# A change to a kernel

A Trainium2 kernel in raw Bass. Each change is traced through the code before it is run; then its result is given, and at the end why.

## The inputs

From the reference program:

~~~python
D_MODEL = 1024
BATCH = 1
SEQ = 512
DEPTH = 1
MIX_WIDTH = D_MODEL
HEAD_DIM = 64
NSA_HEADS = 8
NSA_KV_GROUPS = 2
HEADS_PER_GROUP = NSA_HEADS // NSA_KV_GROUPS
NSA_WIDTH = NSA_HEADS * HEAD_DIM
KV_WIDTH = NSA_KV_GROUPS * HEAD_DIM
CONV_WIDTH = MIX_WIDTH - NSA_WIDTH
CONV_GROUPS = CONV_WIDTH // HEAD_DIM
CONV_K = 3
CMP_STRIDE = 16
CMP_BLOCK = 2 * CMP_STRIDE
CMP_HIDDEN = 128
SLC_BLOCK = 64
SLC_TOPK = 8
WINDOW = 256
Q_BLOCK = 64
FORCE_BONUS = 1.0e4
N_BUCKETS = 32
MAX_DISTANCE = 128
MEM_HEADS = 4
MEM_HEAD_DIM = 64
MEM_WIDTH = MEM_HEADS * MEM_HEAD_DIM
MEM_LEN = 256
FFN_HIDDEN = -(-8 * D_MODEL // (3 * 256)) * 256
RMS_EPS = 1e-6
NEG_INF = -1e30
IN_SIZES = (NSA_WIDTH,) + (KV_WIDTH,) * 6 + (3 * NSA_HEADS,) + (CONV_WIDTH,) * 3
IN_WIDTH = sum(IN_SIZES)
IN_SPLITS = tuple(int(s) for s in np.cumsum(IN_SIZES)[:-1])
CHUNK = 64
LEFT_CHUNKS = 8
A_HEADS = 8
A_HEAD_DIM = 64
A_WIDTH = A_HEADS * A_HEAD_DIM
REL_CLIP = 128
B_HEADS = 4
B_HEAD_DIM = 128
def setup_inputs(seed=0):
    out = dict(first_inputs(seed))
    for name, value in second_inputs(seed + 1).items():
        if name != "x":
            out[name + "_2"] = value
    return out
def setup_inputs(seed=0):
    import zlib
    import numpy as np
    out = dict(_drawn_inputs(seed))
    spreads = {}
    factors = {'b_ada_2': 6.157,
     'norm1_g_2': 8.0,
     'conv_w_2': 4.907,
     'conv_b_2': 64.0,
     'b_igate_2': 64.0,
     'b_fgate_2': 5.329,
     'rel_bias_2': 8.0,
     'mlstm_norm_g_2': 22.005,
     'norm2_g_2': 8.0,
     'final_g_2': 7.875}
    for name, (base, spread) in spreads.items():
        noise = np.random.default_rng([zlib.crc32(name.encode()), seed]).standard_normal(out[name].shape)
        drawn = base * np.exp(spread * noise) if base else spread * noise
        out[name] = __import__('jax').numpy.asarray(drawn.astype(out[name].dtype))
    for name, factor in factors.items():
        out[name] = (out[name] * factor).astype(out[name].dtype)
    return out
~~~

## The kernel

This version passes the check below. Parts that the changes do not touch are left out, as marked.

~~~python
from contextlib import ExitStack
import math
import numpy as np
import concourse.bass as bass
from concourse import mybir
F32 = mybir.dt.float32
F32R = mybir.dt.float32r
U32 = mybir.dt.uint32
ALU = mybir.AluOpType
ACT = mybir.ActivationFunctionType
AX = mybir.AxisListType
P = 128
T = 512
NT = T // P
D = 1024
KD = D // P
NH, HD = 8, 64
# ... lines 18 to 20 left out
FH = 2816
KF = FH // P
# ... lines 23 to 25 left out
PH = 8
# ... lines 27 to 31 left out
ND = NT - 1
NC = 112
GT = 16
# ... lines 35 to 40 stand in the diff
PS = 4
EPS = 1e-6
BIG = 1e30
# ... lines 44 to 56 left out
C_ID, C_ONE, C_IOTA, C_SEL, C_TRI, C_ROW = 0, 128, 256, 384, 896, 1024
# ... lines 58 to 76 left out
def token_tiles(w):
    return w.reshape(4, 2, P, 512).transpose(0, 2, 1, 3).reshape(4, P, 1024)
def weight_stream(i):
    w_in = i["w_in"][0]
    heads = np.concatenate([np.r_[h * HD:(h + 1) * HD, (h + 4) * HD:(h + 5) * HD] for h in range(4)])
# ... lines 82 to 94 stand in the diff
    out.append(tile_k(i["mem_wq"][0]))
    out.append(tile_k(i["mem_wo"][0]).reshape(2, 4, P, 256).transpose(0, 2, 1, 3).reshape(2, P, 1024))
    wg, wu = tile_k(i["ffn_wg"][0]), tile_k(i["ffn_wu"][0])
# ... lines 98 to 118 left out
    rows = i["peer_u_2"][0].reshape(P, P, D).transpose(1, 0, 2)
    keys = i["peer_sub_keys_2"][0].reshape(2, 8, P, P).transpose(0, 3, 1, 2).reshape(2, P, 1024)
    out += [u, v, rows, keys]
# ... lines 122 to 128 stand in the diff
    return np.where(n < 16, n, np.minimum(large, 31))
def spread(table, index, keep):
    out = np.full((table.shape[0],) + index.shape, -BIG, np.float32)
# ... lines 132 to 155 left out
    return np.concatenate([a[n] for n in SMALL], axis=1)
def build(nc, weights, x_in, mem_in, smalls_in, consts_in, sel_in, win_in, cmp_in, band_in, out):
    ctx = ExitStack()
    with ctx:
        def sb(name, shape, dt=F32):
# ... lines 161 to 172 left out
        sq = sb("sq", [P, 2, T])
        rms = sb("rms", [P, T])
        full = sb("full", [P, T])
        rstd = sb("rstd", [P, T])
# ... lines 177 to 198 left out
        qk = at(3500, 8, T)
        vtok = at(7596, NT, 408)
        conv = at(9232, 12, T)
        o_tok = at(15376, NT, T)
        bias_sel = at(17424, NH, T)
        bias_win = at(21520, NH, 384)
        bias_cmp = at(24592, NH, NT, 32)
        hid = at(25616, 2, 2, 32)
        gsig = at(25904, NT, 24)
# ... lines 208 to 216 left out
        h_split = split("h_split", h_base, 0, 2, KD, T)
        conv_split = split("conv_split", arena_base, 9232, 4, 3, T)
# ... lines 219 to 287 left out
        bank = [ctx.enter_context(nc.psum_tensor(f"bank{n}", [P, T], F32)) for n in range(6)]
        wide = ctx.enter_context(nc.psum_tensor("bank6_and_7", [P, 2 * T], F32))
# ... lines 290 to 294 left out
        rowmask = const[:, C_ROW:C_ROW + 1]
        def sm(name, k=0, n=1, rows=P):
            a = SMALL[name][0] + k
            return small[0:rows, a:a + n]
# ... lines 299 to 312 left out
        bias_negated = sem("bias_negated")
        sq_ready = sem("square_ready")
        sq_summed = sem("square_summed")
        rms_ready = sem("rms_ready")
        normed = sem("normed")
        proj_done = sem("proj_done")
        evac_act = sem("evacuated_by_act")
# ... lines 320 to 340 left out
        gates_sig = sem("gates_sigmoid")
        conv_ready = sem("conv_ready")
        cmp_hidden = sem("cmp_hidden")
        cmp_pe_ready = sem("cmp_pe_ready")
        cmp_gelu = sem("cmp_gelu")
# ... lines 346 to 348 left out
        cmp_done = sem("cmp_done")
# ... lines 350 to 401 left out
        act_stored = [sem(f"act_stored{n}") for n in range(2)]
        act_loaded = [sem(f"act_loaded{n}") for n in range(AS)]
        weighed_ready = sem("weighed_ready")
# ... lines 405 to 411 stand in the diff
                ("va", "A" * 4, "2345"), ("vb", "A" * 4, "2345"), ("branch", "AVVA" * KD, "0123"),
                ("w_out2", "V" * 8, "01"), ("pq", "A" * 16, "01")]
        last_tile = {"vtok": lambda n: 3, "mv": lambda n: 1, "mo": lambda n: n // 4, "wd": lambda n: 3 * n + 2,
                     "va": lambda n: 3, "vb": lambda n: 3, "branch": lambda n: n // 4 * 3 + (0, 1, 1, 2)[n % 4]}
        first, takers, bank_of, tile_of, tiles_ = {}, "", [], [], 0
# ... lines 417 to 422 left out
        assert tiles_ == KINDS.count("S")
        def taken(j):
            who = takers[j]
            if who == "F":
                return full_ready, split_base["ff"] + takers[:j + 1].count(who)
            return (evac_act if who == "A" else evac_dve), takers[:j + 1].count(who)
# ... lines 429 to 446 left out
        U_WIN, U_SEL, U_MEM, U_BAND = 0, 32, 64, 80
        G_WIN, G_CMP, G_SEL, G_MEM, G_BAND, GROUPS = 0, 4, 8, 12, 16, 20
        S_BANK = (0, 1, 6, 7)
        def nsa_unit(i):
            return i // NH, (i % NH) // 2 + 4 * (i % 2)
        def win_blocks(i):
            return min(i // NH + 1, 3)
        def causal_blocks(i):
            return i // NH + 1
        def wait(eng, semaphore, value):
            if not isinstance(value, int) or value > 0:
                eng.wait_ge(semaphore, value)
# ... lines 459 to 492 left out
        def _(sp):
# ... lines 494 to 536 left out
                    tile(NE + e + RING)
            for k in range(KD):
                sp.wait_ge(normed, plain_norms[10] + k + 1)
                sp.dma_start(out[k], hT[:, k, :]).then_inc(out_stored, 16)
# ... lines 541 to 550 stand in the diff
                if k > 1:
                    pool.wait_ge(sq_summed, n - 1)
                else:
                    pool.wait_ge(rms_ready, idx)
                    pool.wait_ge(low_ready, splits_before(idx))
                    pool.wait_ge(normed, plain_norms[idx])
                before = sq[:, (n - 1) % 2, :] if k == 1 else rms[:, :]
                nc.gpsimd.tensor_tensor(rms[:, :], before, sq[:, n % 2, :], ALU.add).then_inc(sq_summed, 1)
            count = 0
# ... lines 560 to 568 stand in the diff
                                        w_split[:, (count - 1) % 2, 0, :], ALU.subtract).then_inc(w_ready, 1)
                for idx, name in POOLED.items():
                    for k in range(1, KD):
# ... lines 572 to 579 left out
            def gather(j):
# ... lines 581 to 584 left out
                nc.gpsimd.indirect_dma_start(gathered_rows[:, j % GR, :], None, expert_rows,
                                             bass.IndirectOffsetOnAxis(ap=pick, axis=0)).then_inc(gathered[j % GR], 16)
# ... lines 587 to 595 left out
        def _(act_e):
            a = nc.scalar
            def link(ins, n=[0]):
                n[0] += 1
                ins.then_inc(act_chain, 1)
                act_e.wait_ge(act_chain, n[0])
# ... lines 602 to 606 left out
            def square(idx, k, src, free=T):
                n = norm_base[idx] + k
                if n >= 2:
                    act_e.wait_ge(sq_summed, n - 1)
                a.activation(sq[:, n % 2, 0:free], src(k), ACT.Square).then_inc(sq_ready, 1)
            def root(idx, width, free=T):
                act_e.wait_ge(sq_summed, norm_base[idx + 1])
                wait(act_e, normed, plain_norms[idx])
                wait(act_e, low_ready, splits_before(idx))
                a.activation(rms[:, 0:free], bank[7][:, 0:free], ACT.Sqrt, bias=eps[:, 0:1],
                             scale=1.0 / width).then_inc(rms_ready, 1)
            def norm(idx, src, width, free=T, ready=None):
                for k in range(NORMS[idx]):
                    if ready:
                        act_e.wait_ge(*ready(k))
                    square(idx, k, src, free)
                root(idx, width, free)
            def take_and_norm(idx, name, dst, between=None):
                for k in range(KD):
# ... lines 626 to 628 left out
                    act_e.wait_ge(*taken(first[name] + k))
# ... lines 630 to 633 left out
            def high(name, k, dst, free=T, shift=None):
                n = split_base[name] + k
                act_e.wait_ge(full_ready, n + 1)
                if shift is not None:
                    a.activation(dst, whole(n)[:, 0:free], ACT.Identity, bias=shift(k)).then_inc(high_ready, 1)
                    return
                a.activation(dst, whole(n)[:, 0:free], ACT.Copy).then_inc(high_ready, 1)
# ... lines 641 to 643 left out
            split_tiles = [n for n, kind in enumerate(KINDS) if kind == "S"]
            w_count = [0]
            def weight_high(j, ahead=1):
                upto = tile_of[j] + 1
                if ahead and upto < len(split_tiles) and split_tiles[upto] <= split_tiles[upto - 1] + 4:
                    upto += 1
                while w_count[0] < min(upto, len(split_tiles)):
                    s = w_count[0]
                    w_count[0] += 1
                    n = split_tiles[s]
                    act_e.wait_ge(tile_loaded[n % RING], 16 * (n // RING + 1))
                    if s >= 2:
                        act_e.wait_ge(w_used, s - 1)
                    a.activation(w_split[:, s % 2, 0, :], ring[:, n % RING, :], ACT.Copy).then_inc(w_high, 1)
            def take(j, dst, func=ACT.Copy, scale=1.0, m=P, n=T, bias=0.0):
                weight_high(j)
                act_e.wait_ge(proj_done, j + 1)
                return a.activation(dst, bank[bank_of[j]][0:m, 0:n], func, scale=scale, bias=bias).then_inc(evac_act, 1)
            def softmax(u0, units, blocks, col, after=None):
                for pair in range(units // 2 + 1):
                    for half in range(2):
                        i = 2 * pair + half
                        if i < units:
                            u, w = u0 + i, P * blocks(i)
                            act_e.wait_ge(logits_ready, u + 1)
                            a.activation(prob[:, u % 4, 0:w], prob[:, u % 4, 0:w], ACT.Exp, scale=-1.0,
                                         bias=least[:, col(i):col(i) + 1],
                                         accum_out=total[:, col(i):col(i) + 1]).then_inc(prob_ready, 1)
# ... lines 672 to 685 left out
            act_e.dma_start(bias_sel, sel_in.rearrange("p (a b) -> p a b", a=NH)).then_inc(bias_loaded, 16)
            act_e.dma_start(bias_win, win_in.rearrange("p (a b) -> p a b", a=NH)).then_inc(bias_loaded, 16)
            act_e.dma_start(bias_cmp, cmp_in.rearrange("p (a b c) -> p a b c", a=NH, b=NT)).then_inc(bias_loaded, 16)
            weight_high(0)
            highs(0, h_split)
# ... lines 691 to 716 stand in the diff
                a.activation(kcmp_diag[rows_, g, 0:NCMP], bank[2][rows_, 0:NCMP], ACT.Copy).then_inc(cmp_done, 1)
            for n in range(4):
# ... lines 719 to 727 stand in the diff
                a.activation(prob[:, t, 0:256], prob[:, t, 0:256], ACT.Exp, scale=-1.0).then_inc(cmp_prob, 1)
            for t in range(NT):
                act_e.wait_ge(cmp_turned, 2 + t)
                act_e.wait_ge(pv_done, U_SEL)
# ... lines 732 to 734 left out
                             ACT.Copy).then_inc(cmp_turned_out, 1)
            def square_rows(t):
                act_e.wait_ge(head_out, G_SEL + t + 1)
# ... lines 738 to 745 stand in the diff
            a.activation(o_mean[:, 1, :], o_mean[:, 0, :], ACT.Sqrt, bias=eps[:, 0:1],
                         scale=1.0 / 512).then_inc(o_rms, 1)
            act_e.dma_start(memT, mem_in.rearrange("k p m -> p k m")).then_inc(mem_loaded, 16)
            for c in range(4):
                act_e.wait_ge(o_turned, c + 1)
                a.activation(merged[:, 0, c, :], bank[(6, 7, 2, 3)[c]][:, :], ACT.Copy,
                             scale=sm("gn_nsa", c)).then_inc(o_high, 1)
# ... lines 753 to 776 left out
            a.activation(condT[:, :], sm("cond", 0, 8), ACT.Silu).then_inc(cond_ready, 1)
            for m in range(KF):
# ... lines 779 to 783 left out
                a.activation(ff_gate[:, m % 2, :], bank[bank_of[j]][:, :], ACT.Silu).then_inc(evac_act, 1)
# ... lines 785 to 789 left out
            act_e.dma_start(bias_band, band_in.rearrange("p (a b) -> p a b", a=NH)).then_inc(band_loaded, 16)
# ... lines 791 to 794 left out
            def conv2_silu(k):
                act_e.wait_ge(conv2_acc, k + 1)
                a.activation(cv2[:, k, :], conv_acc[:, k % 2, :], ACT.Silu,
                             bias=sm("conv_b2", k)).then_inc(conv2_ready, 1)
# ... lines 799 to 806 left out
            act_e.wait_ge(*taken(first["if"] + 1))
            link(a.activation(row_a, row_f, ACT.Abs))
            link(a.activation(row_a, row_a, ACT.Exp, scale=-1.0))
            a.activation(row_a, row_a, ACT.Ln, bias=eps[0:BH, 1:2]).then_inc(rows_ln, 1)
# ... lines 811 to 815 left out
            for t in range(NT):
# ... lines 817 to 819 left out
                a.activation(vb[:, t, :, 0:P], bank[bank_of[j]][:, :].rearrange("p (h d) -> p h d", h=BH),
                             ACT.Copy).then_inc(evac_act, 1)
# ... lines 822 to 851 left out
            a.activation(den[:, 16:32], den[:, 0:16], ACT.Sqrt, bias=eps[:, 0:1], scale=1.0 / P).then_inc(hb_rms, 1)
            weight_high(first["branch"])
            highs("yb", yb_split)
            for m in range(KD):
                j = first["branch"] + 4 * m
                for g in range(2):
# ... lines 858 to 861 left out
                    a.activation(gate_ab[:, g, :], bank[bank_of[jg]][:, :], ACT.Sigmoid).then_inc(evac_act, 1)
# ... lines 863 to 865 left out
            for k in range(KD):
                weight_high(first["w_out2"] + k)
                act_e.wait_ge(*taken(first["w_out2"] + k))
# ... lines 869 to 906 left out
            act_e.wait_ge(w_used, KINDS.count("S"))
# ... lines 908 to 944 left out
        def _(dve):
            v = nc.vector
            chain = [0]
            def link(ins):
                chain[0] += 1
                ins.then_inc(dve_chain, 1)
                dve.wait_ge(dve_chain, chain[0])
# ... lines 952 to 956 left out
            def value(name, k, make, free=T):
                n = split_base[name] + k
                wait(dve, low_ready, n - 1)
                make(k, whole(n)[:, 0:free]).then_inc(full_ready, 1)
            def low(name, k, dst, free=T, shift=None):
                n = split_base[name] + k
                dve.wait_ge(high_ready, n + 1)
                if shift is not None:
                    v.scalar_tensor_tensor(out=dst(1), in0=whole(n)[:, 0:free], scalar=shift(k), in1=dst(0),
                                           op0=ALU.add, op1=ALU.subtract).then_inc(low_ready, 1)
                    return
                v.tensor_tensor(dst(1), whole(n)[:, 0:free], dst(0), ALU.subtract).then_inc(low_ready, 1)
# ... lines 969 to 974 left out
            def norm(idx, src, dst, gain, free=T, shift=None, add=False):
                dve.wait_ge(rms_ready, idx + 1)
                link(v.reciprocal(rstd[:, 0:free], rms[:, 0:free]))
                if idx in split_base:
                    def one(k, out_):
                        return v.scalar_tensor_tensor(out=out_, in0=src(k), scalar=gain(k), in1=rstd[:, 0:free],
                                                      op0=ALU.mult, op1=ALU.mult)
                    split_all(idx, one, dst, free, shift)
                    return
                for k in range(NORMS[idx]):
                    one = v.scalar_tensor_tensor(out=src(k) if add else dst(k), in0=src(k), scalar=gain(k),
                                                 in1=rstd[:, 0:free], op0=ALU.mult, op1=ALU.mult)
                    if add:
                        link(one)
                        v.tensor_tensor(dst(k), dst(k), src(k), ALU.add).then_inc(normed, 1)
                    else:
                        one.then_inc(normed, 1)
            def leave(group, heads, col, where, gate=None, adds=None):
                o = bank[4 + group % 2][:, 0:heads * HD].rearrange("p (h d) -> p h d", h=heads)
                by = rrec[:, col:col + heads]
                link(v.reciprocal(by, total[:, col:col + heads]))
                if gate is not None:
                    by = rgate[:, col:col + heads]
                    link(v.tensor_tensor(by, rrec[:, col:col + heads], gate, ALU.mult))
                by = by.unsqueeze(2).to_broadcast([P, heads, HD])
# ... lines 1000 to 1010 stand in the diff
                            continue
                        u, w = u0 + i, P * blocks(i)
                        dve.wait_ge(qk_done, u + 1)
                        if u >= 4:
                            dve.wait_ge(prob_turned, u - 3)
                        x, s = prob[:, u % 4, 0:w], bank[S_BANK[u % 4]][:, 0:w]
                        if bias is None:
                            v.tensor_scalar(x, s, 0.0, 3.0e38, ALU.add, ALU.min,
                                            accum_out=least[:, col(i):col(i) + 1]).then_inc(logits_ready, 1)
                        else:
                            v.tensor_tensor_reduce(x, s, bias(i), 1.0, 3.0e38, ALU.add, ALU.min,
                                                   least[:, col(i):col(i) + 1]).then_inc(logits_ready, 1)
                    behind = 2 * (pair - 2)
                    if behind > 0 and behind % per == 0:
# ... lines 1025 to 1030 stand in the diff
            norm(0, lambda k: xT[:, k, :], lambda part, k: h_split[:, part, k, :], lambda k: sm("norm0", k))
            dve.wait_ge(*taken(first["qk"] + 5))
            for kv in range(2):
                for half in range(2):
                    one = v.tensor_tensor(placed[:, 2 * kv + half, :].rearrange("p (n j) -> p n j", j=16),
                                          qk[:, 4 + kv, :].rearrange("p (n j) -> p n j", j=16),
                                          sm("pe", 16 * half, 16).unsqueeze(1).to_broadcast([P, 32, 16]), ALU.add)
                    one.then_inc(cmp_pe_ready, 1)
            for j in range(4):
                cc, cx, cb = (conv[:, 3 * j + n, :] for n in range(3))
                y = conv_y[:, j % 2, :]
                sem_, val = taken(first["conv"] + 3 * j + 2)
                dve.wait_ge(sem_, val)
                link(v.tensor_tensor(cx, cc, cx, ALU.mult))
                link(v.tensor_scalar(y, cx, sm("conv_w", j), None, ALU.mult))
                for k in range(1, 3):
# ... lines 1047 to 1057 stand in the diff
            def win_bias(i):
                t, h = nsa_unit(i)
# ... lines 1060 to 1067 stand in the diff
                low_ = least[:, 64 + NH * t:64 + NH * t + NH]
                link(v.tensor_tensor(x, bank[S_BANK[t]][:, 0:256].rearrange("p (h n) -> p h n", h=NH),
                                     bias_cmp[:, :, t, :], ALU.add))
# ... lines 1071 to 1073 left out
            for t in range(NT):
                dve.wait_ge(cmp_prob, t + 1)
                link(v.tensor_reduce(total[:, 64 + NH * t:64 + NH * t + NH],
                                     prob[:, t, 0:256].rearrange("p (h n) -> p h n", h=NH), AX.X, ALU.add))
            for t in range(NT):
                dve.wait_ge(cmp_valued, t + 1)
# ... lines 1080 to 1086 stand in the diff
                v.tensor_scalar(o_tok[:, t, :], o_tok[:, t, :], o_mean[:, 0, t:t + 1], None,
                                ALU.mult).then_inc(o_normed, 1)
            for c in range(4):
                dve.wait_ge(o_high, c + 1)
                v.scalar_tensor_tensor(out=merged[:, 1, c, :], in0=bank[(6, 7, 2, 3)[c]][:, :],
                                       scalar=sm("gn_nsa", c), in1=merged[:, 0, c, :],
                                       op0=ALU.mult, op1=ALU.subtract).then_inc(o_low, 1)
# ... lines 1094 to 1123 left out
            def hidden_value(m, out_):
                j = first["ffn"] + 2 * m + 1
                dve.wait_ge(evac_act, taken(j - 1)[1])
# ... lines 1127 to 1148 left out
            for k in range(8):
                sem_, val = taken(first["cv2"] + k)
                dve.wait_ge(sem_, val)
# ... lines 1152 to 1155 left out
                for d in range(1, 4):
                    one = v.scalar_tensor_tensor(out=y[:, d:T], in0=u[:, 0:T - d],
# ... lines 1158 to 1161 left out
                    else:
                        one.then_inc(conv2_acc, 1)
# ... lines 1164 to 1174 left out
            for i in range(BH * NT + 1):
# ... lines 1176 to 1183 left out
                if i >= 1:
# ... lines 1185 to 1191 left out
                    v.scalar_tensor_tensor(out=wqk[:, h % 2, s, 0:w], in0=bank[n % 2][:, 0:w], scalar=scale,
                                           in1=wdec[:, n % 2, 0:w], op0=ALU.mult, op1=ALU.mult).then_inc(lqk_ready, 1)
                if i >= 1 and (i - 1) % NT == NT - 1:
                    h = (i - 1) // NT
                    dve.wait_ge(lpv_done, h + 1)
                    for t in range(NT):
# ... lines 1198 to 1203 left out
                        v.tensor_scalar(hb_tok[:, t, h * P:(h + 1) * P], o[:, 0:P], d, None,
                                        ALU.mult).then_inc(lnum_out, 1)
# ... lines 1206 to 1215 left out
            for n in range(16):
                t, h = divmod(n, BH)
                o = hb_tok[:, t, h * P:(h + 1) * P]
                v.tensor_scalar(o, o, den[:, n:n + 1], None, ALU.mult).then_inc(hb_ready, 1)
# ... lines 1220 to 1224 left out
            for m in range(KD):
                j = first["branch"] + 4 * m
                for g in range(2):
                    dve.wait_ge(evac_act, taken(j + 3 * g)[1])
                    dve.wait_ge(proj_done, j + g + 2)
                    v.tensor_tensor(gate_ab[:, 2 + g, :], bank[bank_of[j + 1 + g]][:, :], gate_ab[:, g, :],
                                    ALU.mult).then_inc(evac_dve, 1)
                dve.wait_ge(evac_dve, taken(j + 2)[1])
# ... lines 1233 to 1236 left out
            for k in range(8):
                j = first["w_out2"] + k
                dve.wait_ge(proj_done, j + 1)
                v.scalar_tensor_tensor(out=xT[:, k, :], in0=bank[bank_of[j]][:, :], scalar=mod[:, 16 + k:17 + k],
                                       in1=xT[:, k, :], op0=ALU.mult, op1=ALU.add).then_inc(evac_dve, 1)
            dve.wait_ge(evac_dve, taken(first["w_out2"] + 7)[1])
            norm(9, lambda k: xT[:, k, :], lambda part, k: h_split[:, part, k, :], lambda k: gmod[:, 8 + k:9 + k],
                 shift=lambda k: mod[:, 24 + k:25 + k])
            def each(n, op):
                for g in range(n):
                    one = op(g)
# ... lines 1248 to 1277 left out
            for t in range(NT):
                tops = s_top[:, t].rearrange("p (h b) k -> p h b k", b=2)
                for lo, hi, c0, width in ((0, 4, 0, 16), (4, 16, 64, 4)):
                    shape = [P, PH, hi - lo, width]
                    one = v.tensor_tensor(cand[:, :, c0:c0 + (hi - lo) * width].rearrange("p h (a b) -> p h a b", b=width),
# ... lines 1283 to 1314 left out
                for half in range(2):
# ... lines 1316 to 1321 left out
                    one = v.tensor_reduce(chosen[:, t, half * P:(half + 1) * P],
                                          eqs.rearrange("p h k a -> p (h k) a"), AX.X, ALU.add)
                    if t == NT - 1 and half:
                        one.then_inc(best_ready, 1)
# ... lines 1326 to 1336 left out
            for t in range(NT):
                one = v.tensor_reduce(gsum[:, 0, t, :], by_head(expd[:, t]), AX.X, ALU.add)
            link(one)
            link(v.reciprocal(gsum[:, 1], gsum[:, 0]))
            for t in range(NT):
                gates_ = chosen[:, t, 2 * P:3 * P] if t else gate0
                one = v.tensor_tensor(by_head(gates_), by_head(expd[:, t]),
                                      gsum[:, 1, t, :].unsqueeze(2).to_broadcast([P, PH, TOPK]), ALU.mult)
                if t:
                    one.then_inc(chosen_ready, 1)
# ... lines 1347 to 1355 left out
            for batch in range(BATCHES):
                slot = slice(batch % 2 * HB, (batch % 2 + 1) * HB)
                row, column, gate = (chosenT[:, n, batch * HB:(batch + 1) * HB].unsqueeze(2).to_broadcast(whole_batch)
# ... lines 1359 to 1364 left out
                v.tensor_tensor(hot2[:, slot, :], hot2[:, slot, :], gate, ALU.mult).then_inc(hot_ready, 1)
                dots_to(TOP_DOTS + batch + 1)
            dots_to(PICKS)
            def axpy(j):
# ... lines 1369 to 1371 left out
                if j == 0:
                    v.tensor_scalar(wide[:, :], rows_, coef[:, 0:1], None, ALU.mult).then_inc(gather_used, 1)
                    return
                dve.wait_ge(gather_used, n)
                v.scalar_tensor_tensor(out=wide[:, :], in0=rows_, scalar=coef[:, j:j + 1], in1=wide[:, :],
                                       op0=ALU.mult, op1=ALU.add).then_inc(gather_used, 1)
            def weigh(e):
# ... lines 1379 to 1383 left out
                v.tensor_tensor(weighed[:, e % 2, :], act_in[:, e % AS, :], gblk[:, b % 2, :, j],
                                ALU.mult).then_inc(weighed_ready, 1)
# ... lines 1386 to 1409 left out
            for k in range(KD):
                dve.wait_ge(peer_turned, k + 1)
                v.scalar_tensor_tensor(out=xT[:, k, :], in0=bank[2 + k % 2][:, :], scalar=mod[:, 40 + k:41 + k],
                                       in1=xT[:, k, :], op0=ALU.mult, op1=ALU.add).then_inc(x3_ready, 1)
# ... lines 1414 to 1416 left out
        def _(pe):
# ... lines 1418 to 1432 left out
                assert KINDS[tile[0]:tile[0] + n] == "A" * n
                tile[0] += n
            def square_sum(idx, k, free=T):
                n = norm_base[idx] + k
                pe.wait_ge(sq_ready, n + 1)
                if k == 0 and idx:
                    pe.wait_ge(rms_ready, idx)
                mm(bank[7][:, 0:free], ones, sq[:, n % 2, 0:free], start=(k == 0),
                   stop=(k == NORMS[idx] - 1)).then_inc(sq_summed, 1)
            def norm(idx, free=T):
                for k in range(NORMS[idx]):
                    square_sum(idx, k, free)
            def sum_over_partitions(idx):
                pe.wait_ge(sq_summed, norm_base[idx] + KD - 1)
                pe.wait_ge(rms_ready, idx)
                mm(bank[7][:, :], ones, rms[:, :], start=True, stop=True).then_inc(sq_summed, 1)
# ... lines 1449 to 1465 left out
            def bank_free(j):
                before = [i for i in range(j) if bank_of[i] == bank_of[j]]
                if before:
                    pe.wait_ge(*taken(before[-1]))
# ... lines 1470 to 1482 left out
                return lambda k: pe.wait_ge(low_ready, split_base[name] + k + 1)
            def dense(count, x, ready=None, n=T):
                for m in range(count):
# ... lines 1486 to 1496 stand in the diff
                            bank_free(j + t)
                        for c in range(per):
                            k = q * per + c
                            last = products(bank[bank_of[j + t]][:, 0:n],
                                            [x[:, part, k, t * P:(t + 1) * P] for part in range(2)],
                                            [w[:, part, c * width:c * width + n] for part in range(2)],
                                            k == 0, k == KD - 1)
# ... lines 1504 to 1510 stand in the diff
                        pe.wait_ge(logits_ready, u - 3)
                    mm(bank[S_BANK[u % 4]][:, 0:P * blocks(i)], q(i), k(i), start=True, stop=True).then_inc(qk_done, 1)
                def turn_prob(i):
                    u = u0 + i
                    pe.wait_ge(prob_ready, u + 1)
                    if u >= 2:
                        pe.wait_ge(probT_ready, u - 1)
                    for c in range(blocks(i)):
                        last = nc.tensor.transpose(bank[2 + u % 2][:, c * P:(c + 1) * P],
                                                   prob[:, u % 4, c * P:(c + 1) * P], ident)
                    last.then_inc(prob_turned, 1)
                def values(i):
                    u, g, h = u0 + i, g0 + i // per, head(i)
                    pe.wait_ge(probT_ready, u + 1)
                    if i % per == 0 and g >= 2:
                        pe.wait_ge(head_out, g - 1)
                    for c in range(blocks(i)):
                        last = mm(bank[4 + g % 2][:, h * HD:(h + 1) * HD], probT[:, u % 2, c * P:(c + 1) * P],
                                  vals(i, c), start=(c == 0), stop=(c == blocks(i) - 1))
                    last.then_inc(pv_done, 1)
                for pair in range(units // 2 + 2):
# ... lines 1532 to 1537 stand in the diff
                        if 1 <= pair <= units // 2:
                            turn_prob(2 * (pair - 1) + half)
            def turn_chosen(t):
                pe.wait_ge(chosen_ready, t + 1)
# ... lines 1542 to 1549 left out
                    for t in range(NT):
                        last = nc.tensor.transpose(bank[2 + c % 2][:, t * P:(t + 1) * P],
                                                   src[:, t, c * P:(c + 1) * P], ident)
                    last.then_inc(turned, 1)
# ... lines 1554 to 1561 stand in the diff
                    if j % 8 == 0:
                        w = weight()
                    w1 = w[:, (j % 8) * P:(j % 8 + 1) * P]
                    for g in range(2):
                        rows_ = slice(g * HD, (g + 1) * HD)
                        last = product(bank[6 - g][0:NCMP, kv * P:(kv + 1) * P],
                                       placed[rows_, 2 * kv + j // 16, j:j + 16 * (NCMP - 1) + 1:16], w1[rows_],
                                       start=(j == 0), stop=(j == 31), last=(j == 31))
# ... lines 1570 to 1581 stand in the diff
            for g in range(2):
# ... lines 1583 to 1588 stand in the diff
                t, h = nsa_unit(i)
                g = h // 4
                return qk[g * HD:(g + 1) * HD, h % 4, t * P:(t + 1) * P]
# ... lines 1592 to 1595 left out
            def nsa_v(i, branch, c):
                g = nsa_unit(i)[1] // 4
                a0 = 256 * branch + g * HD
# ... lines 1599 to 1610 stand in the diff
                for h in range(4):
                    last = mm(by_group[:, h], qk[:, h, t * P:(t + 1) * P], kcmp_diag, start=True, stop=True)
                last.then_inc(cmp_logits, 1)
# ... lines 1614 to 1620 left out
            for t in range(NT):
                pe.wait_ge(cmp_prob, t + 1)
                pe.wait_ge(probT_ready, U_SEL)
# ... lines 1624 to 1641 left out
            for m in range(8):
# ... lines 1643 to 1646 left out
                project(chunks, ready=(lambda k: pe.wait_ge(low_ready, split_base[1] + k + 1) if k < 4 else
# ... lines 1648 to 1656 left out
            s_, val = taken(first["mq"] + 1)
            pe.wait_ge(s_, val)
# ... lines 1659 to 1692 left out
            pe.wait_ge(low_ready, split_base["ff"] + KF)
# ... lines 1694 to 1717 left out
            s_, val = taken(first["vb"] + 3)
            pe.wait_ge(s_, val)
# ... lines 1720 to 1875 left out
~~~

## The check

Each version is built for the chip and then run in the instruction-level simulator with its race detector on. The run must end, and the outputs must be finite and agree with the reference within bounds. A version can fail by a data race, a semaphore race, a deadlock, NaN or inf, wrong values, a read of memory that it has not written, or a refusal by the build. The simulator fills memory that was never written with NaN and refuses most reads of bytes that still belong to an earlier tile. The race detector takes semaphore waits and drains, with what follows from them, as order. Queue order serves between TensorE's matmuls and transposes, except in the row-tile case below; on another engine it does not order a compute instruction's write after an earlier compute instruction's read, whatever the distance. It also counts as data races, when nothing orders them, two engines on one PSUM bank and 32-partition quadrant, reads included; two matmuls from different row tiles of one tiling mode into one bank and quadrant; and two Pool instructions in which different Q7 cores both read or both write the same 16 partitions, the cores being counted from each operand's start partition. A wait on an engine's compute instruction covers its earlier compute instructions. Most reads of SBUF or PSUM bytes last written under another tensor's name are refused, padding included.

## Change 1, to the kernel above

~~~diff
--- before.py
+++ after.py
@@ -35,6 +35,7 @@
 HOT = 16
 HB = 8
 PICKS = 128
+NEGATED = 8
 GR = 7
 WS = 4
 AS = 4
@@ -82,13 +83,14 @@
     out = [tile_k(w_in[:, heads])]
     for c in (512, 640, 768, 1024):
         out.append(tile_k(w_in[:, c:c + 128]))
-    out.append(token_tiles(np.pad(w_in[:, 896:1304], ((0, 0), (0, 104)))))
     for j in range(4):
         for c in (1816, 2328, 1304):
             out.append(tile_k(w_in[:, c + j * P:c + (j + 1) * P]))
-    for w in (i["cmp_k_w1"][0], i["cmp_v_w1"][0]):
-        one = w.reshape(4, 8, HD, P).transpose(0, 2, 1, 3).reshape(4, HD, 1024)
-        out.append(np.concatenate([one, one], axis=1))
+        if j == 0:
+            for w in (i["cmp_k_w1"][0], i["cmp_v_w1"][0]):
+                one = w.reshape(4, 8, HD, P).transpose(0, 2, 1, 3).reshape(4, HD, 1024)
+                out.append(np.concatenate([one, one], axis=1))
+    out.append(token_tiles(np.pad(w_in[:, 896:1304], ((0, 0), (0, 104)))))
     out.append(tile_k(i["w_out"][0]))
     out.append(tile_k(i["mem_wkv"][0][:, :256]))
     out.append(i["mem_wkv"][0][:, 256:].reshape(2, 4, P, 256).transpose(0, 2, 1, 3).reshape(2, P, 1024))
@@ -122,7 +124,7 @@
     return np.concatenate(out, axis=0)
 ADA = [3] * 4 + [2] * (KF - 4)
 ADA_AT = [sum(ADA[:m]) for m in range(KF + 1)]
-KINDS = ("S" * 24 + "R" * 8 + "S" * (8 + 8) + "SSAAA" * 4 + "SSAA" * (KF - 4) + "S" * 24
+KINDS = ("S" * 11 + "R" * 8 + "S" * 13 + "S" * (8 + 8) + "SSAAA" * 4 + "SSAA" * (KF - 4) + "S" * 24
          + "S" * (8 + 8 + 2 + 4 + 4 + 4) + "SSS" * KD + "S" * (8 + 16))
 def buckets(n):
     large = 16 + np.floor(np.log(np.maximum(n, 1) / 16) / math.log(8) * 16 + 1e-9).astype(np.int64)
@@ -405,7 +407,7 @@
         p_hi_ready = sem("p_hi_ready")
         p_lo_ready = sem("p_lo_ready")
         out_stored = sem("out_stored")
-        PROJ = [("qk", "A" * 8, "01"), ("vtok", "A" * 4, "2345"), ("conv", "A" * 12, "01"), ("w_out", "A" * 8, "01"),
+        PROJ = [("qk", "A" * 8, "01"), ("conv", "A" * 12, "01"), ("vtok", "A" * 4, "2345"), ("w_out", "A" * 8, "01"),
                 ("mk", "A" * 2, "01"), ("mv", "A" * 2, "23"), ("mq", "A" * 2, "01"), ("mo", "A" * 8, "01"),
                 ("ffn", "AF" * KF, "01"), ("wd", "A" * 8, "01"),
                 ("qk2", "A" * 8, "01"), ("cv2", "A" * 8, "01"), ("if", "AA", "01"), ("og", "A" * 4, "01"),
@@ -541,10 +543,13 @@
             sp.wait_ge(out_stored, 16 * KD)
         @block.gpsimd
         def _(pool):
-            def negate(biases_):
-                for b in biases_:
-                    v = b.rearrange("p a b -> p (a b)") if len(b.shape) == 3 else b.rearrange("p a b c -> p (a b c)")
-                    nc.gpsimd.tensor_scalar(v, v, -1.0, None, ALU.mult).then_inc(bias_negated, 1)
+            flat_biases = [b.rearrange("p a b -> p (a b)")[:, n:n + D] for b in (bias_win, bias_sel)
+                           for n in range(0, NH * b.shape[2], D)]
+            flat_biases.append(bias_cmp.rearrange("p a b c -> p (a b c)"))
+            assert len(flat_biases) == NEGATED
+            def negate(n):
+                v = flat_biases[n]
+                nc.gpsimd.tensor_scalar(v, v, -1.0, None, ALU.mult).then_inc(bias_negated, 1)
             def add_square(idx, k):
                 n = norm_base[idx] + k
                 pool.wait_ge(sq_ready, n + 1)
@@ -560,9 +565,10 @@
             for n, kind in enumerate(KINDS):
                 if kind != "S":
                     continue
-                if count == 24:
+                if count == 13:
                     pool.wait_ge(bias_loaded, 48)
-                    negate((bias_sel, bias_win, bias_cmp))
+                if 13 <= count < 13 + NEGATED:
+                    negate(count - 13)
                 count += 1
                 pool.wait_ge(w_high, count)
                 nc.gpsimd.tensor_tensor(w_split[:, (count - 1) % 2, 1, :], ring[:, n % RING, :],
@@ -691,26 +697,23 @@
             j = first["qk"]
             for k in range(8):
                 take(j + k, qk[:, k, :], scale=QS if k < 4 else 1.0)
-            j = first["vtok"]
-            for t in range(NT):
-                take(j + t, vtok[:, t, :], n=408)
-            act_e.wait_ge(evac_act, 12)
-            a.activation(gsig, vtok[:, :, 384:408], ACT.Sigmoid).then_inc(gates_sig, 1)
             j = first["conv"]
-            for k in range(12):
+            for k in range(3):
                 take(j + k, conv[:, k, :])
-            norm(1, lambda k: conv[:, 3 * k, :], 512, ready=lambda k: (conv_ready, k + 1))
+            weight_high(j + 3, ahead=0)
             for kv in range(2):
                 act_e.wait_ge(cmp_hidden, kv + 1)
                 for g in range(2):
                     a.activation(hid_rows[0:NCMP, 2 * kv + g, :], bank[6 - g][0:NCMP, kv * P:(kv + 1) * P],
                                  ACT.Gelu_apprx_tanh).then_inc(cmp_gelu, 1)
+            take(j + 3, conv[:, 3, :])
             act_e.wait_ge(cmp_turned, 1)
             act_e.wait_ge(cmp_zeroed, 1)
             turned_hid = bank[4][:, 0:P].rearrange("p (a c) -> p a c", a=4)[:, :, 0:NCMP]
             a.activation(hid[:, 0, :, 0:NCMP], turned_hid[:, 0:2], ACT.Copy)
             a.activation(hid_four[:, :, :, 0:NCMP], turned_hid[:, 2:4].unsqueeze(2).to_broadcast([P, 2, 4, NCMP]),
                          ACT.Copy).then_inc(cmp_turned_out, 1)
+            take(j + 4, conv[:, 4, :])
             act_e.wait_ge(cmp_kv, 1)
             for g in range(2):
                 rows_ = slice(g * HD, (g + 1) * HD)
@@ -719,9 +722,22 @@
                 rows_ = slice(32 * n, 32 * n + 32)
                 a.activation(vcmp_diag[rows_, :, n, :], bank[2][rows_, 128:256].rearrange("p (g d) -> p g d", g=2),
                              ACT.Copy).then_inc(cmp_done, 1)
-            weight_high(first["w_out"], ahead=0)
-            for k in range(4):
-                high(1, k, conv_split[:, k, 1, :])
+            for k in range(5, 12):
+                take(j + k, conv[:, k, :])
+            def square_conv(k):
+                act_e.wait_ge(conv_ready, k + 1)
+                square(1, k, lambda k: conv[:, 3 * k, :])
+            square_conv(0)
+            square_conv(1)
+            j = first["vtok"]
+            weight_high(j, ahead=0)
+            square_conv(2)
+            square_conv(3)
+            root(1, 512)
+            for t in range(NT):
+                take(j + t, vtok[:, t, :], n=408)
+            act_e.wait_ge(*taken(j + 3))
+            a.activation(gsig, vtok[:, :, 384:408], ACT.Sigmoid).then_inc(gates_sig, 1)
             softmax(U_WIN, 32, win_blocks, lambda i: i // NH * NH + nsa_unit(i)[1])
             for t in range(NT):
                 act_e.wait_ge(cmp_shifted, t + 1)
@@ -738,8 +754,13 @@
                 wait(act_e, o_square, t)
                 a.activation(sq[:, 0, :], o_tok[:, t, :], ACT.Square,
                              accum_out=o_mean[:, 0, t:t + 1]).then_inc(o_square, 1)
+            def beside_selected(pair):
+                if pair % 3 == 0 and pair // 3 - 1 in range(4):
+                    high(1, pair // 3 - 1, conv_split[:, pair // 3 - 1, 1, :])
+                if pair % 4 == 0 and pair >= 8:
+                    square_rows(pair // 4 - 2)
             softmax(U_SEL, 32, causal_blocks, lambda i: 32 + i // NH * NH + nsa_unit(i)[1],
-                    after=lambda pair: square_rows(pair // 4 - 2) if pair % 4 == 0 and pair >= 8 else None)
+                    after=beside_selected)
             for t in range(3, NT):
                 square_rows(t)
             act_e.wait_ge(o_square, NT)
@@ -1000,11 +1021,11 @@
                 if adds is None:
                     v.tensor_tensor(where, o, by, ALU.mult).then_inc(head_out, 1)
                     return
-                part = full[:, 0:heads * HD].rearrange("p (h d) -> p h d", h=heads)
+                part = sq[:, 1, 0:heads * HD].rearrange("p (h d) -> p h d", h=heads)
                 link(v.tensor_tensor(part, o, by, ALU.mult))
                 dve.wait_ge(head_out, adds + 1)
                 v.tensor_tensor(where, where, part, ALU.add).then_inc(head_out, 1)
-            def attend(u0, units, per, blocks, bias, col, done):
+            def attend(u0, units, per, blocks, bias, col, done, after=None):
                 for pair in range(units // 2 + 3):
                     for i in (2 * pair, 2 * pair + 1):
                         if i >= units:
@@ -1025,6 +1046,8 @@
                         n = behind // per - 1
                         dve.wait_ge(pv_done, u0 + (n + 1) * per)
                         done(n)
+                    if after:
+                        after(pair)
             v.memset(kcmp_diag, 0.0)
             v.memset(hid_four, 0.0)
             v.memset(vcmp_diag, 0.0).then_inc(cmp_zeroed, 1)
@@ -1047,11 +1070,7 @@
                     link(v.scalar_tensor_tensor(out=y[:, k:T], in0=cx[:, 0:T - k], scalar=sm("conv_w", 4 * k + j),
                                                 in1=y[:, k:T], op0=ALU.mult, op1=ALU.add))
                 v.tensor_tensor(cc, cb, y, ALU.mult).then_inc(conv_ready, 1)
-            dve.wait_ge(gates_sig, 1)
-            link(v.tensor_scalar(gsig[:, 0, 0:24:3], gsig[:, 0, 0:24:3], rowmask, None, ALU.mult))
-            norm(1, lambda k: conv[:, 3 * k, :], lambda part, k: conv_split[:, k, 1 + part, :],
-                 lambda k: sm("gn_conv", k))
-            dve.wait_ge(bias_negated, 3)
+            dve.wait_ge(bias_negated, NEGATED)
             def sel_bias(i):
                 t, h = nsa_unit(i)
                 return bias_sel[:, h, 384 - P * t:T]
@@ -1060,8 +1079,12 @@
                 return bias_win[:, h, max(256 - P * t, 0):384]
             def o_heads(t):
                 return o_tok[:, t, :].rearrange("p (h d) -> p h d", h=NH)
-            attend(U_WIN, 32, NH, win_blocks, win_bias, lambda i: i // NH * NH + nsa_unit(i)[1],
-                   lambda t: leave(G_WIN + t, NH, NH * t, o_heads(t), gate=gsig[:, t, 2:24:3]))
+            def window_out(t):
+                if t == 0:
+                    dve.wait_ge(gates_sig, 1)
+                    link(v.tensor_scalar(gsig[:, 0, 0:24:3], gsig[:, 0, 0:24:3], rowmask, None, ALU.mult))
+                leave(G_WIN + t, NH, NH * t, o_heads(t), gate=gsig[:, t, 2:24:3])
+            attend(U_WIN, 32, NH, win_blocks, win_bias, lambda i: i // NH * NH + nsa_unit(i)[1], window_out)
             for t in range(NT):
                 dve.wait_ge(cmp_logits, t + 1)
                 x = prob[:, t, 0:256].rearrange("p (h n) -> p h n", h=NH)
@@ -1080,7 +1103,20 @@
                 leave(G_CMP + t, NH, 64 + NH * t, o_heads(t), gate=gsig[:, t, 0:24:3], adds=G_WIN + t)
             def selected_out(t):
                 leave(G_SEL + t, NH, 32 + NH * t, o_heads(t), gate=gsig[:, t, 1:24:3], adds=G_CMP + t)
-            attend(U_SEL, 32, NH, causal_blocks, sel_bias, lambda i: 32 + i // NH * NH + nsa_unit(i)[1], selected_out)
+            def conv_value(k, out_):
+                return v.scalar_tensor_tensor(out=out_, in0=conv[:, 3 * k, :], scalar=sm("gn_conv", k), in1=rstd[:, :],
+                                              op0=ALU.mult, op1=ALU.mult)
+            def split_conv(pair):
+                if pair == 1:
+                    dve.wait_ge(rms_ready, 2)
+                    link(v.reciprocal(rstd[:, :], rms[:, :]))
+                k, step = divmod(pair - 2, 3)
+                if k in range(4) and step == 0:
+                    value(1, k, conv_value)
+                if k in range(4) and step == 2:
+                    low(1, k, lambda part: conv_split[:, k, 1 + part, :])
+            attend(U_SEL, 32, NH, causal_blocks, sel_bias, lambda i: 32 + i // NH * NH + nsa_unit(i)[1], selected_out,
+                   after=split_conv)
             dve.wait_ge(o_rms, 1)
             link(v.reciprocal(o_mean[:, 0, :], o_mean[:, 1, :]))
             for t in range(NT):
@@ -1486,11 +1522,13 @@
                     w = weight()
                     project(tile_chunks(w, x), n=n, ready=ready if m == 0 else None)
                     release(1)
-            def token_major(x, n, tiles=NT, per=2):
+            def token_major(x, n, tiles=NT, per=2, before=None):
                 width = D // per
                 j = job[0]
                 job[0] += tiles
                 for q in range(KD // per):
+                    if before:
+                        before(q)
                     w = weight()
                     for t in range(tiles):
                         if q == 0:
@@ -1504,7 +1542,7 @@
                         if k == KD - 1:
                             last.then_inc(proj_done, 1)
                     release(1)
-            def attend(u0, g0, units, per, q, k, blocks, head, vals):
+            def attend(u0, g0, units, per, q, k, blocks, head, vals, before_turn=None):
                 def scores(i):
                     u = u0 + i
                     if u >= 4:
@@ -1532,6 +1570,8 @@
                     if pair < units // 2:
                         scores(2 * pair)
                         scores(2 * pair + 1)
+                    if pair == 1 and before_turn:
+                        before_turn()
                     for half in range(2):
                         if pair >= 2:
                             values(2 * (pair - 2) + half)
@@ -1554,8 +1594,7 @@
             pe.wait_ge(consts_in_sem, 32)
             norm(0)
             dense(8, h_split, ready=after_split(0))
-            token_major(h_split, 408)
-            dense(12, h_split)
+            dense(3, h_split)
             pe.wait_ge(cmp_pe_ready, 4)
             for kv in range(2):
                 for j in range(32):
@@ -1570,12 +1609,13 @@
                     if j % 8 == 7:
                         release(1, raw_used)
                 last.then_inc(cmp_hidden, 1)
-            norm(1)
+            dense(1, h_split)
             for c in range(4):
                 pe.wait_ge(cmp_gelu, c + 1)
                 last = nc.tensor.transpose(bank[4][:, c * 32:c * 32 + NCMP], hid_rows[0:NCMP, c, :],
                                            const[0:NCMP, C_ID:C_ID + NCMP])
             last.then_inc(cmp_turned, 1)
+            dense(1, h_split)
             pe.wait_ge(cmp_turned_out, 1)
             for g in range(2):
                 mm(bank[2][:, 0:NCMP], sm("w2k", g * P, P), hid[:, 0, g, 0:NCMP], start=(g == 0), stop=(g == 1))
@@ -1583,6 +1623,13 @@
                 last = mm(bank[2][:, 128 + g * HD:128 + (g + 1) * HD], hid_four[:, g].rearrange("p a b -> p (a b)"),
                           sm("w2v", 0, HD), start=True, stop=True)
             last.then_inc(cmp_kv, 1)
+            dense(7, h_split)
+            def sum_conv(q):
+                if q >= 2:
+                    square_sum(1, 2 * q - 4)
+                    square_sum(1, 2 * q - 3)
+            pe.wait_ge(cmp_done, 6)
+            token_major(h_split, 408, before=sum_conv)
             def nsa_head(i):
                 return nsa_unit(i)[1]
             def nsa_q(i):
@@ -1599,12 +1646,11 @@
                 return vtok[:, c, a0:a0 + HD]
             def first_near(i):
                 return max(i // NH - 2, 0)
-            for s_, val in (taken(first["conv"] - 1), taken(first["conv"] + 11)):
-                pe.wait_ge(s_, val)
+            pe.wait_ge(*taken(first["conv"] + 11))
             pe.wait_ge(rms_ready, 2)
-            pe.wait_ge(cmp_done, 6)
             attend(U_WIN, G_WIN, 32, NH, nsa_q, lambda i: nsa_k(i, 1, first_near(i)), win_blocks, nsa_head,
-                   lambda i, c: nsa_v(i, 1, first_near(i) + c))
+                   lambda i, c: nsa_v(i, 1, first_near(i) + c),
+                   before_turn=lambda: pe.wait_ge(*taken(first["vtok"] + 3)))
             pe.wait_ge(logits_ready, U_SEL)
             for t in range(NT):
                 by_group = bank[S_BANK[t]][:, 0:256].rearrange("p (g h n) -> p h g n", g=2, h=4)
~~~

### Trace

1. Hunks in order.
- `NEGATED = 8`: a constant.
- `weight_stream`: the order becomes qk, conv j=0, two cmp MLP matrices, conv j=1..3, vtok.
- `KINDS`: `"S"*11 + "R"*8 + "S"*13`.
- `PROJ`: conv goes before vtok; banks stay 01 and 2345.
- Pool: biases are negated in eight pieces, from split tile 13 on; semaphore `bias_negated`.
- Act: three conv takes, then the gelus, take 3, turned copies, take 4, kcmp/vcmp copies, takes 5..11, squares, root, vtok, gates. The highs of split 1 move into the selected softmax.
- DVE: `part` moves from `full` to `sq[:,1]`; `attend` gets `after`; the gate wait and mask move into `window_out`; `split_conv` runs beside the selected branch.
- PE: `token_major` gets `before`; `attend` gets `before_turn`; dense is 3, cmp MLP, 1, turn, 1, kv, 7, then vtok with the sums; the waits before `attend` change.

2. Stream. qk has 4+4=8 tiles and conv j=0 has 3, which makes 11 S. The cmp matrices give 2·4=8 R. Nine conv plus four vtok make 13 S. The total is still 24 S and 8 R. `PROJ` lists 8, 12, 4, and Act takes in that order, so `taken` counts agree: conv ends at 20 and vtok at 24.

3. Negation. `bias_win` is 8·384=3072, three pieces; `bias_sel` is 4096, four; `bias_cmp` is 8·4·32=1024, one. The sum is 8, matching the assert. `bias_loaded` 48 precedes the first, and `dve.wait_ge(bias_negated, NEGATED)` precedes the reads. The operands are SBUF, which Pool may use.

4. Can Act and PE lock at the vtok projection? vtok tiles are s=20..23. `weight_high(j, ahead=0)` goes up to s=23, which waits for `w_used` 22, so q=0 and q=1 must be used. PE calls `sum_conv` for those without waiting for squares. Squares 0 and 1 are already issued. At q=2 PE sums both, which releases `square_conv(2)` and `(3)`; q=3 sums those. Root follows. The cycle does not form.

5. Act around the raw tiles. `take(first conv + 2)` has s=10; the next split tile is n=19, beyond 10+4, so no look-ahead happens. `weight_high(j + 3, ahead=0)` then wants s=11, tile n=19: it waits for `tile_loaded` and for `w_used` 10. PE's raw stage needs only `cmp_pe_ready` 4, from DVE after qk+5, besides its tiles. No cycle appears in the printed lines; the SP slot waits are left out.

6. The gelus, at their new place. PE runs `for kv in range(2)`, `for j in range(32)`, and for g=0,1 writes `bank[6 - g][0:NCMP, kv * P:(kv + 1) * P]`. So kv=0 writes columns 0..127 of banks 6 and 5, and kv=1 writes columns 128..255 of the same two banks, same partitions. `last.then_inc(cmp_hidden, 1)` stands inside the kv loop, so value 1 comes after kv=0 and value 2 after kv=1. Act does `act_e.wait_ge(cmp_hidden, kv + 1)` and, at kv=0, reads `bank[6 - g][0:NCMP, 0:128]` once value 1 is there. What keeps PE's kv=1 matmuls off the banks during that read?

7. The version before: Act reached the gelus after `norm(1, ...)`, whose `root` waits for `sq_summed` at `norm_base[2]`. PE issued `norm(1)` after the whole cmp loop, so that wait covered both kv passes. The change removes that norm from before the gelus, and the ordering goes with it.

8. Does another new line close it? PE between kv=0 and kv=1 has `w = weight()` and `release(1, raw_used)`, with no wait on `cmp_gelu`; its first such wait stands later, at the transposes. On Act, the load of tile n=19 can follow from the release of an earlier ring tile. The kv=1 tiles are n=15..18. RING's definition is left out, but only a ring of one slot would make tile 19 wait for tile 18's release; a deeper ring leaves at least the matmuls with tile 18 (j=24..31) uncovered. `w_used` 10 concerns split tiles before the raw ones. The `proj_done` wait of conv 2 is earlier too. Nothing orders Act's kv=0 reads against PE's kv=1 writes.

9. Does the disjoint column range excuse it? The Trainium skill's PSUM page says two engines on one bank and 32-partition quadrant at once raise `PSUM_COLLISION`, even at different addresses. Both accesses start at partition 0, quadrant 0, banks 6 and 5. It is a conflict under the check.

10. Banks of vtok. PE waits for `cmp_done` 6 before `token_major`, so reads of bank 2 are finished, and Act's earlier reads of banks 4 and 5 with them. In `attend`, scores use banks 0, 1, 6, 7: `taken(conv+11)` and `rms_ready` 2 cover those. Banks 2..5 are first written by `turn_prob` and `values`; `before_turn` at pair 1 waits for vtok+3 before them. Sound.

11. `part` in `sq[:,1]`: its last earlier reader is `square_sum(1,3)`, finished before `cmp_logits`, on which DVE waits. Act's `square_rows` uses `sq[:,0]`. Whether `whole(n)` touches sq is left out.

12. `split_conv`: value at pairs 2, 5, 8, 11; Act's high at pairs 3, 6, 9, 12; DVE's low at 4, 7, 10, 13. Act's softmax needs DVE logits only from about the same pair, so value(0) precedes the DVE work that later Act pairs need. `rms` is read after `rms_ready` 2. No fault shows.

13. Weighing: counts, ring order and the vtok interleave hold. The forecast rests on gelu kv=0 reading banks 6 and 5 while PE's kv=1 matmuls write them, with no semaphore between. It comes early and is present on every schedule, so the race detector should report a PSUM bank conflict first.

Verdict before the run: it fails with a data race (chance of passing: 5 in 100).

### Result

The version failed with a data race.

~~~text
PsumBankConflict: PSUM bank conflict (core 0): Activation READ(bank6_and_7) and the earlier PE WRITE(bank6_and_7) both use PSUM bank 6, partitions 0-31, and nothing orders them: the earlier instruction is PE instruction #397 and engine Activation is only synchronized with PE instructions through #353.
Prior Instruction I-11908 :  PE Matmult out=[dt.float32@bank6_and_7_set+128:[[1024, 31], [1, 128]]] in=[dt.float32@ring_set+2816:[[4096, 64], [1, 128]], dt.float32@arena_set+1566:[[28400, 64], [16, 31]]] start_tensor_calc=False stop_tensor_calc=False tile_size=(64, 32) tile_position=(0, 0) 
Current Instruction I-3580 : ACT Activation wait:S[cmp_hidden]>=1 out=[dt.float32@arena_set+2048:[[28400, 31], [1, 128]]] in=[dt.float32@bank6_and_7_set:[[1024, 31], [1, 128]], 0, 1, 0] func=ActivationFunctionType.Gelu_apprx_tanh  update:S[cmp_gelu]++1
~~~

## Trying a fix

Steps 6 to 9 found this fault. PE instruction #397 is a kv=1 matmul, writing bank 6 from offset 128; ACT I-3580 is the kv=0 gelu, waiting only for `cmp_hidden` 1, hence synchronized through #353. Both gelu passes must wait for 2, which covers bank 5 too.

~~~diff
--- before.py
+++ after.py
@@ -702,6 +702,6 @@
                 take(j + k, conv[:, k, :])
             weight_high(j + 3, ahead=0)
+            act_e.wait_ge(cmp_hidden, 2)
             for kv in range(2):
-                act_e.wait_ge(cmp_hidden, kv + 1)
                 for g in range(2):
                     a.activation(hid_rows[0:NCMP, 2 * kv + g, :], bank[6 - g][0:NCMP, kv * P:(kv + 1) * P],
~~~

The second `cmp_hidden` increment follows every kv=1 matmul, so all reads of banks 6 and 5 come after PE's writes; `cmp_done` 6 holds back the next writes there. PE's first wait on `cmp_gelu` stands after both passes, so no cycle appears, and `weight_high(j + 3, ahead=0)` still precedes the wait. The remaining risk is a fault that the early stop hid, in the vtok interleave, the selected branch or left-out lines. A pass is more likely than not. Chance of passing: 83 in 100.

The patched version passed the check.

The pass confirms that the new wait removes the conflict in the simulator; the patched version was not run on a chip. The patch cures the fault and keeps the rest of the change. It gives up the overlap of the first two Gelus with the second `kv` pass. Writing that pass to banks 2 and 3, which are idle there, with the Gelus reading from them, would be another place to mend, not tested.

## Why change 1 failed

Before the change, the `root` of Act's `norm(1, ...)` ordered the Gelus after both `kv` passes. By that page, overlap on a chip raises an error and may give wrong data, so a chip would be exposed too (not run).

The trace in hindsight. The forecast before the run was right. Steps 6 and 7 decided it, and both hold: `cmp_hidden` reaches 1 between the two passes, and the removed norm had supplied the missing order. The message's ring offset, 2816 = 2·1024 + 768 in a row of 4096, means four slots. With the column offset of the second pass, that places the write at tile 18, j=30, inside the j=24..31 that step 8 left uncovered. The words "hence synchronized through #353" in the section on the fix are false: 60 products of the second pass precede j=30, g=0 in PE's order, so that pass began no later than #337, and `cmp_hidden` 1 covers at most #336. Act was therefore already ordered after some matmuls of the second pass, and the last claim of step 8, that nothing in that step orders the kv=0 reads against the kv=1 writes ("Nothing orders"), goes too far. With four slots the likely source is Act's wait for tile 19, which takes the slot of tile 15; SP's wait is left out. That order ends before #397, so the conflict stands. The pass of the patched version settles, for the simulator, the doubts in steps 5, 11 and 12, which rested partly on left-out lines (SP slot waits, `whole(n)`, the softmax body).

To carry over. When a change moves a norm or other block away from in front of a PSUM read, list the waits it carried, and check that every other engine's access to that bank and quadrant, later loop passes into other columns included, is still ordered before the read or after it.
